# A change to a kernel

A Trainium2 kernel in Tile for eight cores. Each change is traced through the code before it is run; then its result is given, and at the end why.

## The inputs

From the reference program:

~~~python
D_MODEL = 1024
BATCH = 1
SEQ = 1024
DEPTH = 1
N_META = 16
CONF_DIM = D_MODEL
CONF_KERNEL = 31
SSM_EXPAND = 2
D_INNER = SSM_EXPAND * D_MODEL
SSM_HEADDIM = 64
SSM_HEADS = D_INNER // SSM_HEADDIM
SSM_GROUPS = 4
HEADS_PER_GROUP = SSM_HEADS // SSM_GROUPS
D_STATE = 128
SSM_CONV = 7
CHUNK = 128
META_PAD = CHUNK - N_META
XBC_DIM = D_INNER + 2 * SSM_GROUPS * D_STATE
D_FF = -(-8 * D_MODEL // (3 * 256)) * 256
IN_SPLITS = (CONF_DIM, CONF_DIM, D_INNER, D_INNER, SSM_GROUPS * D_STATE, SSM_GROUPS * D_STATE,
             SSM_HEADS, SSM_HEADS, D_MODEL, D_MODEL)
IN_DIM = sum(IN_SPLITS)
EPS = 1e-6
kernel_name = "gated_conformer_bissd_hybrid_block"
_first_inputs = setup_float32
_narrow_inputs = setup_float32
~~~

The reference program's inputs, by name, type and shape, before any split over the cores:

~~~text
x: bfloat16 [1, 1024, 1024]
meta_tokens: bfloat16 [16, 1024]
norm_mix: bfloat16 [1, 1024]
w_in: bfloat16 [1, 1024, 9280]
conv_dw_w: bfloat16 [1, 31, 1024]
conv_dw_b: bfloat16 [1, 1024]
conv_ln_g: bfloat16 [1, 1024]
conv_ln_b: bfloat16 [1, 1024]
conv_out_w: bfloat16 [1, 1024, 1024]
ssm_conv_w: bfloat16 [1, 7, 3072]
ssm_conv_b: bfloat16 [1, 3072]
dt_bias_f: bfloat16 [1, 32]
dt_bias_b: bfloat16 [1, 32]
a_log_f: bfloat16 [1, 32]
a_log_b: bfloat16 [1, 32]
ssm_d: bfloat16 [1, 32]
ssm_norm_w: bfloat16 [1, 2048]
ssm_out_w: bfloat16 [1, 2048, 1024]
w_o: bfloat16 [1, 1024, 1024]
norm_ffn: bfloat16 [1, 1024]
w_gate: bfloat16 [1, 1024, 2816]
w_up: bfloat16 [1, 1024, 2816]
w_down: bfloat16 [1, 2816, 1024]
norm_final: bfloat16 [1024]
~~~

## The kernel

This version passes the check below. Lines that stand in the diff are not repeated here, as marked.

~~~python
import numpy as np
import ml_dtypes
from concourse import mybir
import concourse.bass as bass
from concourse.kernels.custom_comms import mesh
AF = mybir.ActivationFunctionType
OP = mybir.AluOpType
BF = mybir.dt.bfloat16
F32 = mybir.dt.float32
ALL = ("core_a", "core_b", "hbm")
G8 = [list(range(8))]
T = 1040
NEG = -1.0e30
def input_shard_spec():
    return {
        "conv_dw_w": (None, None, ALL),
        "conv_dw_b": (None, ALL),
        "dt_bias_f": (None, ALL),
        "dt_bias_b": (None, ALL),
        "a_log_f": (None, ALL),
        "a_log_b": (None, ALL),
        "ssm_d": (None, ALL),
        "ssm_norm_w": (None, ALL),
    }
def _consts():
    p = np.arange(128)[:, None]
    q = np.arange(128)[None, :]
    tri = np.concatenate([(p <= q), (p >= q), (p > q), (p < q), np.ones((128, 128)), (p == q)], axis=1).astype(np.float32)
    ident = (p == q).astype(np.float32)
# ... lines 30 to 43 stand in the diff
    V, S, P, PE = nc.vector, nc.scalar, nc.gpsimd, nc.tensor
    tri_np, bfc_np = _consts()
    tri_d = nc.inline_tensor(tri_np, name="c_tri")
    bfc_d = nc.inline_tensor(bfc_np, name="c_bf")
    pid = nc.sync.partition_id()
    grp = pid // 2
    from contextlib import ExitStack
    with ExitStack() as es:
        W = es.enter_context(tc.sbuf_pool(name="W", bufs=1))
        X = es.enter_context(tc.sbuf_pool(name="X", bufs=1))
        PS = es.enter_context(tc.psum_pool(name="PS", bufs=8))
        class Reg:
            def __init__(self, pool, start, end):
                self.pool, self.p, self.end, self.start = pool, start, end, start
            def __call__(self, name, shape, dt=BF):
                n = int(np.prod(shape[1:])) * mybir.dt.size(dt)
                n = (n + 31) // 32 * 32
                at = self.p
                self.p += n
                assert self.p <= self.end, (name, self.p, self.end)
                return self.pool.tile(list(shape), dt, name=name, tag=name, offset=at)
        def ps(dt=F32):
# ... lines 66 to 75 stand in the diff
        wt = {}
        for key, w in [("dt", 8), ("gg", 128), ("gv", 128), ("xs", 256), ("B", 128), ("C", 128), ("z", 256), ("gc", 128), ("gs", 128)]:
            wt[key] = R0("w_" + key, [128, 8, w])
        mine = R0("mine", [128, 8, 128])
# ... lines 80 to 99 stand in the diff
        half = R2("half", [128, 8], F32)
        dcol_bf = R2("dcol", [128, 2])
        dtb_bf = R2("dtb", [128, 16])
        D = [R2(f"D{i}", [128, 9, 8], F32) for i in range(8)]
        dec = R2("dec", [128, 9, 8], F32)
        wst = R2("wst", [128, 9, 8], F32)
        Q2 = R2("Q2", [128, 9, 8], F32)
        tri = R2("tri", [128, 768], F32)
        xown = R2("xown", [128, 1024])
        th0 = R2.p
        th = R2("th", [128, 1024])
        vt0 = R2.p
        vT = R2("vT", [128, 8, 264])
        vt1 = R2.p
        vR = R2("vR", [128, 8, 264])
        aR = R2("aR", [128, 8, 128])
        gR = R2("gR", [128, 8, 2, 128])
        mc = R2("mc", [128, 8, 128])
        lns = R2("lns", [128, 4, 128], F32)
        gt0 = R2.p
        VL = R2("VL", [128, 8, 2, 32])
# ... lines 121 to 137 stand in the diff
        nc.scalar.dma_start(out=vrow0[0:8, :], in_=ins["norm_mix"][0].rearrange("(r c) -> r c", c=128))
        nc.scalar.dma_start(out=bfc[:], in_=bfc_d[:, :])
        nc.sync.dma_start(out=xm[0:16], in_=ins["meta_tokens"][:, :])
        def wl(key, o, w, off):
            nc.sync.dma_start(out=wt[key][:, :, o:o + w], in_=win[:, :, bass.ds(off, w)])
        wl("gg", 0, 128, pid * 128 + 1024)
# ... lines 144 to 157 stand in the diff
            ss, rr, r2 = st[:, i:i + 1], st[:, 2 + i:3 + i], st[:, 4 + i:5 + i]
            S.activation(th[:n], t[:n], AF.Square, accum_out=ss[:n])
            V.tensor_scalar(rr[:n], ss[:n], 1.0 / 1024, 1e-6, OP.mult, OP.add)
            P.tensor_tensor(r2[:n], rr[:n], half[:n, 0:1], OP.pow)
            V.tensor_scalar(xsc[:n], t[:n], r2[:n], None, OP.mult)
            pp = ps(BF)
            for k in range(8):
                PE.transpose(pp[:, k * 128:k * 128 + n], xsc[:n, k * 128:(k + 1) * 128], ident[:n, :n])
            V.tensor_tensor(dst, pp[:].rearrange("p (k t) -> p k t", k=8)[:, :, :n],
                            vec0[:].unsqueeze(2).to_broadcast([128, 8, n]), OP.mult)
        pt = ps(BF)
        PE.transpose(pt[:, 0:8], vrow0[0:8, :], ident[0:8, 0:8])
        V.tensor_copy(vec0[:], pt[:, 0:8])
# ... lines 171 to 176 stand in the diff
        def vload(keys, src, n):
            nonlocal rows
            nc.scalar.dma_start(out=vrow[rows:rows + n, :], in_=src)
            for k_, r_ in keys:
                RW[k_] = rows + r_
            rows += n
        sreg = nc.scalar.partition_id()
# ... lines 184 to 194 stand in the diff
        vload([("dwb", 0)], ins["conv_dw_b"][:, :], 1)
        vload([("nf", 0)], ins["norm_ffn"][0].rearrange("(r c) -> r c", c=128), 8)
        vload([("lg", 0)], ins["conv_ln_g"][0].rearrange("(r c) -> r c", c=128), 8)
        vload([("lb", 0)], ins["conv_ln_b"][0].rearrange("(r c) -> r c", c=128), 8)
        vload([("nw", 0)], ins["ssm_norm_w"][0].rearrange("(r c) -> r c", c=128), 2)
        assert rows <= 128
        for i, k in enumerate(["dt_bias_f", "dt_bias_b", "a_log_f", "a_log_b"]):
            nc.scalar.dma_start(out=dtb_bf[:, 4 * i:4 * i + 4], in_=ins[k][0:1, :].to_broadcast([128, 4]))
        nc.scalar.dma_start(out=tri[:], in_=tri_d[:, :])
        sd = ins["ssm_d"][:, :]
        for h in range(4):
            nc.scalar.dma_start(out=dcol_bf[64 * (h % 2):64 * (h % 2) + 64, h // 2:h // 2 + 1],
                                in_=sd[0:1, h:h + 1].to_broadcast([64, 1]))
        pt = ps(BF)
        PE.transpose(pt[:, 0:128], vrow[:], ident)
# ... lines 210 to 223 stand in the diff
        P.memset(VL[:], 0.0)
        P.memset(VR[:], 0.0)
        P.memset(VL[:, :, :, 12:24], 1.0)
        P.memset(VR[:, :, :, 0:12], 1.0)
        nega = smalls[:, 32:40]
        S.activation(nega, dtb_bf[:, 8:16], AF.Exp)
        V.tensor_scalar(nega, nega, -1.0, None, OP.mult)
        SEG = [(16, 512), (528, 512)]
        def proj(w, meta):
            outp = []
            for (s, n) in SEG + ([(0, 16)] if meta else []):
                b = ps()
                for k in range(8):
                    r_ = hn[:, (s - 16) // 128:(s - 16) // 128 + 4, k, :] if n == 512 else hm[:, k, :]
                    o_ = b[:].rearrange("p (r t) -> p r t", r=4) if n == 512 else b[:, :16]
                    mm(o_, w[:, k, :], r_, k == 0, k == 7)
                outp.append((b, s, n))
            return outp
        dps = ps()
        for c in range(9):
            n = 128 if c < 8 else 16
            for k in range(8):
                mm(dps[:n, c * 8:c * 8 + 8], hn[:, c, k, :] if c < 8 else hm[:, k, :], wt["dt"][:, k, :], k == 0, k == 7)
        V.tensor_tensor(D[0][:, 0:8, :], dps[:, 0:64].rearrange("p (c e) -> p c e", c=8),
                        dtb_bf[:, 0:8].unsqueeze(1).to_broadcast([128, 8, 8]), OP.add)
        V.tensor_tensor(D[0][:16, 8, :], dps[:16, 64:72], dtb_bf[:16, 0:8], OP.add)
        V.scalar_tensor_tensor(ab, dr, -1.0, dr, OP.mult, OP.min)
        for (bg, s, n), (bv, _, _) in zip(proj(wt["gg"], True), proj(wt["gv"], True)):
# ... lines 252 to 257 stand in the diff
        V.tensor_scalar(tmp, dtt, 1e-18, None, OP.max)
        S.activation(lnd, tmp, AF.Ln)
        V.tensor_tensor(adt, dtt, nega.unsqueeze(1).to_broadcast([128, 9, 8]), OP.mult)
        for i, w in enumerate([wt["xs"][:, :, 0:128], wt["xs"][:, :, 128:256], wt["B"], wt["C"]]):
            for q, (b, s, n) in enumerate(proj(w, True)):
                if q == 0:
# ... lines 264 to 269 stand in the diff
        a4 = adt.rearrange("p c (d h) -> p c d h", d=2)
        mm(cview[:, :, 0], tri[:, 0:128], a4[:, :, 0], True, True)
        mm(cview[:, :, 1], tri[:, 128:256], a4[:, :, 1], True, True)
        mm(sview[:, :, 0], tri[:, 256:384], a4[:, :, 0], True, True)
        mm(sview[:, :, 1], tri[:, 384:512], a4[:, :, 1], True, True)
        mm(cps[:, 144:216], tri[:, 512:640], adt.rearrange("p c e -> p (c e)"), True, True)
        V.tensor_copy(cumv, cps[:, 0:72].rearrange("p (c e) -> p c e", c=9))
        V.tensor_tensor(sufv, cps[:, 72:144].rearrange("p (c e) -> p c e", c=9), lnd, OP.add)
# ... lines 278 to 289 stand in the diff
            for i in range(3):
                o = dst[:, :, :, off + 4 * i:off + 4 * i + 4]
                sv = src[:, 0:8, :].rearrange("p c (d h) -> p c d h", d=2)
                V.tensor_copy(o, sv)
                if i < 2:
# ... lines 295 to 331 stand in the diff
            b = ps()
            for k in range(8):
                mm(b[:].rearrange("p (r t) -> p r t", r=4), wt["z"][:, k, 128 * j:128 * j + 128], hn[:, 4 * q:4 * q + 4, k, :], k == 0, k == 7)
            S.activation(sz[:, j, s - 16:s - 16 + 512], b[:], AF.Silu)
        def g_unit(gi, q):
            b = ps()
# ... lines 338 to 358 stand in the diff
        rtmp = [RD(f"rtmp{i}", [128, 256]) for i in range(2)]
        V.tensor_tensor(sq[:], aR[:], aR[:], OP.mult)
        b = ps()
        for k in range(8):
            mm(b[:, 0:1], aR[:, k], ones[:, 0:1], k == 0, k == 7)
        for k in range(8):
            mm(b[:, 1:2], sq[:, k], ones[:, 0:1], k == 0, k == 7)
        sc = lns[:, 0, 0:16]
        V.tensor_scalar(sc[:, 0:2], b[:, 0:2], 1.0 / 1024, None, OP.mult)
        V.tensor_tensor(sc[:, 2:3], sc[:, 0:1], sc[:, 0:1], OP.mult)
        V.scalar_tensor_tensor(sc[:, 3:4], sc[:, 1:2], 1e-6, sc[:, 2:3], OP.add, OP.subtract)
        P.tensor_tensor(sc[:, 4:5], sc[:, 3:4], half[:, 0:1], OP.pow)
        identf = tri[:, 640:768]
        V.tensor_scalar(lns[:, 1], identf, sc[:, 0:1], None, OP.mult)
        V.tensor_scalar(lns[:, 2], identf, sc[:, 4:5], None, OP.mult)
        b = ps()
        mm(b[:, 0:256], tri[:, 512:640], lns[:, 1:3].rearrange("p a t -> p (a t)"), True, True)
        V.tensor_tensor(ln[:], aR[:], b[:, 0:128].unsqueeze(1).to_broadcast([128, 8, 128]), OP.subtract)
# ... lines 377 to 382 stand in the diff
            return Pst[:, c + 1, 256:512]
        def rec(E, src, c, d0):
            tmp_ = rtmp[d0]
            E.tensor_tensor(tmp_[:].rearrange("p (h q) -> p h q", h=4), src.rearrange("p (h q) -> p h q", h=4),
                            dec[:, c, 4 * d0:4 * d0 + 4].unsqueeze(2).to_broadcast([128, 4, 64]), OP.mult)
            o = Pst[:, c, 256 * d0:256 * d0 + 256]
            E.tensor_tensor(o, tmp_[:], o, OP.add)
        for c in range(7):
            rec(V, SF(c), c, 0)
        for c in range(6, 0, -1):
            rec(P, SB_(c), c, 1)
        ypb = None
        ssb = ps()
        for c in range(8):
            j0 = 16 + c * 128
            ef, eb, m_, m2, cf, cb = sm[c % 2]
            g = ps()
            mm(g[:, 0:128], cv[:, 2, j0:j0 + 128], cv[:, 3, j0:j0 + 128], True, True)
            gs_ = gsm[c % 2]
            S.activation(gs_[:], g[:, 0:128], AF.Copy)
# ... lines 403 to 420 stand in the diff
            for pr in range(2):
                for step in range(3):
                    for hh in range(2):
                        h = 2 * pr + hh
                        o = ypb[pr][64 * hh:64 * hh + 64, (c % 4) * 128:(c % 4) * 128 + 128]
                        last = 2 if c < 7 else 1
                        if step == 0:
                            mm(o, xbt[:, c, 64 * h:64 * h + 64], m2[:, h], True, False)
                        elif step == 1:
                            mm(o, SF(c)[:, 64 * h:64 * h + 64], cf[:, h], False, last == 1)
                        elif c < 7:
                            mm(o, SB_(c)[:, 64 * h:64 * h + 64], cb[:, h], False, True)
            if c % 4 == 3:
                q0 = (c // 4) * 512
                s0 = 4 * (c // 4)
                for pr in range(2):
                    V.scalar_tensor_tensor(vtmp[pr][:], cv[:, pr, 16 + q0:16 + q0 + 512], dcol_bf[:, pr:pr + 1], ypb[pr][:], OP.mult, OP.add)
                    V.tensor_tensor(vtmp[pr][:], vtmp[pr][:], sz[:, pr, q0:q0 + 512], OP.mult)
                    S.activation(vsq[:, pr], vtmp[pr][:], AF.Square)
                    V.tensor_scalar(vT[:, s0:s0 + 4, 128 * pr:128 * pr + 128], vtmp[pr][:].rearrange("p (s t) -> p s t", s=4), vc("nw", pr), None, OP.mult)
                for s in range(4):
                    for pr in range(2):
                        mm(ssb[:, s0 + s:s0 + s + 1], vsq[:, pr, 128 * s:128 * s + 128], ones[:, 0:1], pr == 0, pr == 1)
                V.tensor_copy(vT[:, s0:s0 + 4, 256], ssb[:, s0:s0 + 4])
                V.tensor_tensor(vT[:, s0:s0 + 4, 257], ssb[:, s0:s0 + 4], vT[:, s0:s0 + 4, 256], OP.subtract)
        mesh.tile_mesh_alltoall_device(tc, vR[:], vT[:], replica_groups=G8)
        for hf in range(2):
            b = ps()
# ... lines 449 to 458 stand in the diff
        RV = Reg(X, vt0, vt1)
# ... lines 460 to 477 stand in the diff
        V.tensor_tensor(rsd[:], ident.unsqueeze(1).to_broadcast([128, 4, 128]), sg4[:, 8:12].unsqueeze(2).to_broadcast([128, 4, 128]), OP.mult)
        rb = ps()
        mm(rb[:], ones, rsd[:].rearrange("p g t -> p (g t)"), True, True)
        S.activation(rsb[:], rb[:].rearrange("p (g t) -> p g t", g=4), AF.Copy)
        for g in range(4):
            V.tensor_tensor(vN[:, 2 * g:2 * g + 2], vR[:, 2 * g:2 * g + 2, 0:256].rearrange("p r (a t) -> p r a t", a=2),
                            rsb[:, g].unsqueeze(1).unsqueeze(1).to_broadcast([128, 2, 2, 128]), OP.mult)
        for hf in range(2):
            b = ps()
# ... lines 487 to 493 stand in the diff
        nc.sync.dma_start(out=wd[:], in_=ins["w_down"][0].rearrange("(k p) n -> p k n", p=128))
        for hf in range(2):
            b = ps()
            for k in range(8):
                mm(b[:], mT[:, k], wo[:, k, 512 * hf:512 * hf + 512], k == 0, k == 7)
            V.scalar_tensor_tensor(h2[:, 512 * hf:512 * hf + 512], b[:], 0.5, xown[:, 512 * hf:512 * hf + 512], OP.mult, OP.add)
            S.activation(hb[:, 512 * hf:512 * hf + 512], h2[:, 512 * hf:512 * hf + 512], AF.Copy)
            pp = ps(BF)
            for k in range(4):
                PE.transpose(pp[:, k * 128:(k + 1) * 128], hb[:, 512 * hf + k * 128:512 * hf + (k + 1) * 128], ident)
            V.tensor_tensor(hT[:, 4 * hf:4 * hf + 4], pp[:, 0:512].rearrange("p (k t) -> p k t", k=4),
                            vec[:, RW["nf"] + 4 * hf:RW["nf"] + 4 * hf + 4].unsqueeze(2).to_broadcast([128, 4, 128]), OP.mult)
        S.activation(hj[:], h2[:], AF.Square, accum_out=s2[:, 0:1])
        V.tensor_scalar(s2[:, 1:2], s2[:, 0:1], 1.0 / 1024, 1e-6, OP.mult, OP.add)
        P.tensor_tensor(s2[:, 2:3], s2[:, 1:2], half[:, 0:1], OP.pow)
        h1 = W.tile([128, 2816], BF, name="h1", tag="h1", offset=49152)
        h1T = W.tile([128, 22, 128], BF, name="h1T", tag="h1T", offset=49152 + 5632)
        def ffn_t(nb):
            o = nb * 512
            n = 512 if nb < 5 else 256
            pp = ps(BF)
# ... lines 515 to 530 stand in the diff
        h3 = W.tile([128, 1024], F32, name="h3", tag="h3", offset=49152 + 11264)
        dn = [ps(), ps()]
        for k in range(22):
            for hf in range(2):
                mm(dn[hf][:], h1T[:, k], wd[:, k, 512 * hf:512 * hf + 512], k == 0, k == 21)
        for hf in range(2):
            V.tensor_tensor(h3[:, 512 * hf:512 * hf + 512], dn[hf][:], h2[:, 512 * hf:512 * hf + 512], OP.add)
        S.activation(hj[:], h3[:], AF.Square, accum_out=s2[:, 3:4])
        V.tensor_scalar(s2[:, 4:5], s2[:, 3:4], 1.0 / 1024, 1e-6, OP.mult, OP.add)
        P.tensor_tensor(s2[:, 5:6], s2[:, 4:5], half[:, 0:1], OP.pow)
        V.scalar_tensor_tensor(fin[:], h3[:], s2[:, 5:6], nfb[:], OP.mult, OP.mult)
        allo = X.tile([128, 8, 1024], BF, name="allo", tag="allo", offset=0)
        mesh.tile_mesh_allgather_device(tc, allo[:], fin[:], "R p f -> S p R f", replica_groups=G8)
        nc.sync.dma_start(out=outs[0][0].rearrange("(r p) f -> p r f", p=128), in_=allo[:])
~~~

## The check

Each version is built for the chip and then run in the instruction-level simulator with its race detector on. The run must end, and the outputs must be finite and agree with the reference within bounds. A version can fail by a data race, a semaphore race, a deadlock, NaN or inf, wrong values, a read of memory that it has not written, or a refusal by the build. The simulator fills memory that was never written with NaN and refuses most reads of bytes that still belong to an earlier tile. Tile gives a tile its slot at its first write; tiles of one tag take their slots in the order in which the code first writes them, while other ready work may be reordered; a deadlock over slots is found when the kernel is built.

## Change 1, to the kernel above

~~~diff
--- before.py
+++ after.py
@@ -30,14 +30,12 @@
     maskf = np.where(p <= q, 0.0, NEG)
     maskb = np.where(p >= q, 0.0, NEG)
     r = np.arange(128)
-    onesA = np.zeros((128, 4, 128), np.float32)
-    for i in range(4):
-        onesA[32 * i + 12:32 * i + 24, i, :] = 1.0
-    blk = np.zeros((128, 4), np.float32)
-    blk[r, r // 32] = 1.0
+    onesE = np.zeros((128, 128), np.float32)
+    onesE[r % 32 >= 24, :] = 1.0
     ind = np.zeros((128, 4), np.float32)
     ind[r, r % 4] = 1.0
-    bfc = np.concatenate([ident, maskf, maskb, np.ones((128, 128)), onesA.reshape(128, 512), blk, ind], axis=1)
+    m32 = (p % 32 == np.arange(32)[None, :]).astype(np.float32)
+    bfc = np.concatenate([ident, maskf, maskb, np.ones((128, 128)), onesE, ind, m32], axis=1)
     return tri, bfc.astype(ml_dtypes.bfloat16)
 def kernel(tc, ins, outs):
     nc = tc.nc
@@ -66,10 +64,13 @@
             return PS.tile([128, 512 if dt == F32 else 1024], dt, name="b", tag="b")
         def mm(out, lhsT, rhs, start, stop):
             return PE.matmul(out, lhsT, rhs, start=start, stop=stop)
-        wcs = W.tile([128, 24, 1024], BF, name="wcs", tag="wcs", offset=0)
-        RW_ = Reg(W, 49152, 65536)
-        sm = [[RW_(f"sm{i}_{k}", [128, 4, 128]) for k in range(6)] for i in range(2)]
-        xw = [RW_(f"xw{i}", [128, 2, 4, 64]) for i in range(2)]
+        wc = W.tile([128, 8, 1024], BF, name="wc", tag="wc", offset=0)
+        RS = Reg(W, 16384, 49152)
+        Ss = [RS(f"Ss{i}", [128, 4, T + 8]) for i in range(3)]
+        Sa = W.tile([128, 4, T + 16], BF, name="Sa", tag="Sa", offset=49152)
+        DR = es.enter_context(tc.tile_pool(name="DR", bufs=1, space=bass.MemoryType.DRAM))
+        da = DR.tile([128, T + 16], BF, name="da", tag="da")
+        dx = [DR.tile([128, T + 8], BF, name=f"dx{i}", tag=f"dx{i}") for i in range(4)]
         R0 = Reg(X, 0, 45056)
         hn = R0("hn", [128, 8, 8, 128])
         hm = R0("hm", [128, 8, 16])
@@ -80,20 +81,25 @@
         xm = R0("xm", [128, 1024])
         xsc = R0("xsc", [128, 1024])
         R1 = Reg(X, 45056, 90112)
-        dgc = R1("dgc", [128, 31, 128])
-        dgs = R1("dgs", [128, 28, 128])
+        stat = R1("stat", [128, 64, 32])
+        rd0 = R1.p
+        Ss.append(R1("Ss3", [128, 4, T + 8]))
+        rd1 = R1.p
         raw0 = R1.p
-        raw = R1("raw", [128, 4, T + 6])
+        raw = R1("raw", [128, 4, T + 8])
         raw1 = R1.p
         apad = R1("apad", [128, T + 16])
         cv = R1("cv", [128, 4, T])
         sz = R1("sz", [128, 2, 1024])
         xbt = R1("xbt", [128, 9, 384])
         R2 = Reg(X, 90112, 147200)
-        bfc = R2("bfc", [128, 1032])
+        bfc = R2("bfc", [128, 676])
         vrow0 = R2("vrow0", [128, 128])
         vrow = R2("vrow", [128, 128])
         vec0 = R2("vec0", [128, 8], F32)
+        wcol = R2("wcol", [128, 64])
+        gsc = R2("gsc", [128, 16])
+        ecum = R2("ecum", [128, 9, 8], F32)
         vec = R2("vec", [128, 128], F32)
         st = R2("st", [128, 16], F32)
         smalls = R2("smalls", [128, 64], F32)
@@ -121,17 +127,17 @@
         VR = R2("VR", [128, 8, 2, 32])
         R2.p = gt0 + 4096
         ssd0 = R2.p
-        L4 = R2("L4", [128, 4, 4, 128])
+        L4 = R2("L4", [128, 4, 128])
         R4 = R2("R4", [128, 4, 4, 128])
         Pst = R2("Pst", [128, 9, 512])
-        ssd1 = R2.p
+        ssd1 = 147200
         ident = bfc[:, 0:128]
         maskf = bfc[:, 128:256]
         maskb = bfc[:, 256:384]
         ones = bfc[:, 384:512]
-        onesA = bfc[:, 512:1024].rearrange("p (i l) -> p i l", i=4)
-        blk = bfc[:, 1024:1028]
-        ind = bfc[:, 1028:1032]
+        onesE = bfc[:, 512:640]
+        ind = bfc[:, 640:644]
+        m32 = bfc[:, 644:676]
         x = ins["x"][0]
         win = ins["w_in"][0].rearrange("(k p) n -> p k n", p=128)
         nc.sync.dma_start(out=xown[:], in_=x[bass.ds(pid * 128, 128), :])
@@ -144,14 +150,12 @@
         wl("gv", 0, 128, pid * 128)
         wl("dt", 0, 4, pid * 4 + 7168)
         wl("dt", 4, 4, pid * 4 + 7200)
-        wl("xs", 0, 256, pid * 256 + 4096)
-        wl("B", 0, 128, grp * 128 + 6144)
-        wl("C", 0, 128, grp * 128 + 6656)
-        wl("z", 0, 256, pid * 256 + 2048)
-        wl("gc", 0, 128, pid * 128 + 7232)
-        wl("gs", 0, 128, pid * 128 + 8256)
-        nc.sync.dma_start(out=wcs[:, 0:8], in_=ins["conv_out_w"][0].rearrange("(k p) n -> p k n", p=128))
-        nc.sync.dma_start(out=wcs[:, 8:24], in_=ins["ssm_out_w"][0].rearrange("(k p) n -> p k n", p=128))
+        ngate = [0]
+        def gate(src):
+            i = ngate[0]
+            ngate[0] += 1
+            nc.sync.dma_start(out=gsc[0:1, i:i + 1], in_=src)
+            return gsc[0:1, i:i + 1]
         V.memset(half[:], -0.5)
         V.memset(vrow[:], 0.0)
         def norm_t(t, n, dst, i):
@@ -171,6 +175,14 @@
         norm_t(xown, 128, mine[:], 0)
         mesh.tile_mesh_allgather_device(tc, hn[:].rearrange("p r k t -> p r (k t)"), mine[:].rearrange("p k t -> p (k t)"),
                                         "R p f -> S p R f", replica_groups=G8)
+        gate(gate(mine[0:1, 0, 0:1]))
+        wl("xs", 0, 256, pid * 256 + 4096)
+        wl("B", 0, 128, grp * 128 + 6144)
+        wl("C", 0, 128, grp * 128 + 6656)
+        wl("gc", 0, 128, pid * 128 + 7232)
+        wl("gs", 0, 128, pid * 128 + 8256)
+        wl("z", 0, 256, pid * 256 + 2048)
+        nc.sync.dma_start(out=wc[:], in_=ins["conv_out_w"][0].rearrange("(k p) n -> p k n", p=128))
         norm_t(xm, 16, hm[:], 1)
         rows = 0
         RW = {}
@@ -184,11 +196,19 @@
         sg2 = sreg // 2
         sw = ins["ssm_conv_w"][0]
         sbias = ins["ssm_conv_b"][0:1, :]
-        vload([("dww", 0)], ins["conv_dw_w"][0], 31)
-        vload([("sw0", 0)], sw[:, bass.ds(sreg * 256, 128)], 7)
-        vload([("sw1", 0)], sw[:, bass.ds(sreg * 256 + 128, 128)], 7)
-        vload([("sw2", 0)], sw[:, bass.ds(sg2 * 128 + 2048, 128)], 7)
-        vload([("sw3", 0)], sw[:, bass.ds(sg2 * 128 + 2560, 128)], 7)
+        dw = ins["conv_dw_w"][0]
+        for q in range(8):
+            nj = 4 if q < 7 else 3
+            nc.scalar.dma_start(out=vrow[4 * q:4 * q + 4, 0:32 * nj].rearrange("g (j c) -> g j c", c=32),
+                                in_=dw[4 * q:4 * q + nj, :].rearrange("j (g c) -> g j c", c=32))
+        for (r0, ng, co) in [(32, 8, sreg * 256), (48, 4, sg2 * 128 + 2048), (56, 4, sg2 * 128 + 2560)]:
+            for q in range(2):
+                nj = 4 - q
+                nc.scalar.dma_start(out=vrow[r0 + ng * q:r0 + ng * q + ng, 0:32 * nj].rearrange("g (j c) -> g j c", c=32),
+                                    in_=sw[4 * q:4 * q + nj, bass.ds(co, 32 * ng)].rearrange("j (g c) -> g j c", c=32))
+        rows = 64
+        def srow(i, q, g):
+            return 32 + q * 8 + 4 * i + g if i < 2 else 32 + 8 * i + 4 * q + g
         vload([("sb0", 0), ("sb1", 1)], sbias[0, bass.ds(sreg * 256, 256)].rearrange("(r c) -> r c", c=128), 2)
         vload([("sb2", 0)], sbias[:, bass.ds(sg2 * 128 + 2048, 128)], 1)
         vload([("sb3", 0)], sbias[:, bass.ds(sg2 * 128 + 2560, 128)], 1)
@@ -210,14 +230,12 @@
         V.tensor_copy(vec[:], pt[:, 0:128])
         def vc(key, j=0):
             return vec[:, RW[key] + j:RW[key] + j + 1]
-        for k in range(31):
-            V.tensor_scalar(dgc[:, k], ident, vc("dww", k), 0.5, OP.mult, OP.mult)
-        for i in range(4):
-            for k in range(7):
-                V.tensor_scalar(dgs[:, i * 7 + k], ident, vc(f"sw{i}", k), None, OP.mult)
+        V.tensor_scalar(wcol[:, 0:32], vec[:, 0:32], 0.5, None, OP.mult)
+        V.tensor_copy(wcol[:, 32:64], vec[:, 32:64])
+        V.tensor_tensor(stat[:], m32.unsqueeze(1).to_broadcast([128, 64, 32]), wcol[:].unsqueeze(2).to_broadcast([128, 64, 32]), OP.mult)
         P.memset(apad[:, T:T + 16], 0.0)
         P.memset(raw[:, :, 0:3], 0.0)
-        P.memset(raw[:, :, T + 3:T + 6], 0.0)
+        P.memset(raw[:, :, T + 3:T + 8], 0.0)
         dr, ab, dtt, lnd, adt, cumv, sufv, tmp = [z_[:] for z_ in D]
         P.memset(dr, -60.0)
         P.memset(vT[:, :, 256:264], 0.0)
@@ -252,6 +270,12 @@
             tt = th[:, (s - 16) % 1024:(s - 16) % 1024 + n] if n == 512 else smalls[:, 16:32]
             S.activation(tt, bg[:, :n], AF.Tanh, scale=0.5)
             V.scalar_tensor_tensor(apad[:, s:s + n], tt, 1.0, bv[:, :n], OP.add, OP.mult)
+        def bounce(dst, dr_, src, w):
+            nc.sync.dma_start(out=dr_[:, :], in_=src)
+            for j in range(4):
+                nc.sync.dma_start(out=dst[32 * j:32 * j + 32, :, 0:w - 3],
+                                  in_=dr_[:, j:j + w - 3].rearrange("(g c) t -> c g t", c=32))
+        bounce(Sa, da, apad[:], T + 16)
         S.activation(ab, ab, AF.Exp)
         S.activation(ab, ab, AF.Ln, bias=1.0)
         V.scalar_tensor_tensor(dtt, dr, 0.0, ab, OP.max, OP.add)
@@ -264,6 +288,7 @@
                     S.activation(raw[:, i, 3 + s:3 + s + n], b[:, :n], AF.Copy)
                 else:
                     V.tensor_copy(raw[:, i, 3 + s:3 + s + n], b[:, :n])
+            bounce(Ss[i], dx[i], raw[:, i], T + 8)
         cps = ps()
         cview = cps[:, 0:72].rearrange("p (c d h) -> p c d h", c=9, d=2)
         sview = cps[:, 72:144].rearrange("p (c d h) -> p c d h", c=9, d=2)
@@ -278,12 +303,14 @@
         V.tensor_tensor(Q2[:], lnd, cumv, OP.subtract)
         S.activation(dec[:], cps[:, 144:216].rearrange("p (c e) -> p c e", c=9), AF.Exp)
         S.activation(wst[:], sufv, AF.Exp)
+        S.activation(ecum[:], cps[:, 0:72].rearrange("p (c e) -> p c e", c=9), AF.Exp)
         aC = X.tile([128, 1024], BF, name="aC", tag="aC", offset=th0)
         for hf in range(2):
             b = ps()
-            for k in range(31):
-                o = 512 * hf + 1 + k
-                mm(b[:], dgc[:, k], apad[:, o:o + 512], k == 0, k == 30)
+            for q in range(8):
+                for g in range(4):
+                    PE.matmul(b[32 * g:32 * g + 32, :], lhsT=stat[:, 4 * q + g, :], rhs=Sa[:, g, 512 * hf + 1 + 4 * q:512 * hf + 513 + 4 * q],
+                              start=q == 0, stop=q == 7, tile_position=(0, 32 * g))
             S.activation(aC[:, 512 * hf:512 * hf + 512], b[:], AF.Identity, bias=vc("dwb"))
         mesh.tile_mesh_alltoall_device(tc, aR[:], aC[:].rearrange("p (s t) -> p s t", s=8), replica_groups=G8)
         def split(dst, off, src):
@@ -295,37 +322,17 @@
                     V.tensor_tensor(sv, sv, o, OP.subtract)
         split(VL, 0, Q2[:])
         split(VR, 12, cumv)
+        ec = ecum[:, 0:8, :].rearrange("p c (d h) -> p c d h", d=2)
+        V.tensor_copy(VR[:, :, :, 24:28], ec)
+        V.tensor_tensor(VR[:, :, :, 28:32], ec, VR[:, :, :, 24:28], OP.subtract)
         tl, tr = ps(BF), ps(BF)
         for j in range(4):
             PE.transpose(tl[:, j * 128:(j + 1) * 128], VL[:, 2 * j:2 * j + 2].rearrange("p c d r -> p (c d r)"), ident)
             PE.transpose(tr[:, j * 128:(j + 1) * 128], VR[:, 2 * j:2 * j + 2].rearrange("p c d r -> p (c d r)"), ident)
+        V.tensor_copy(L4[:], tl[:, 0:512].rearrange("p (j s) -> p j s", j=4))
         for j in range(4):
-            V.tensor_tensor(L4[:, j], tl[:, j * 128:(j + 1) * 128].unsqueeze(1).to_broadcast([128, 4, 128]),
-                            blk.unsqueeze(2).to_broadcast([128, 4, 128]), OP.mult)
             V.tensor_tensor(R4[:, j], tr[:, j * 128:(j + 1) * 128].unsqueeze(1).to_broadcast([128, 4, 128]),
                             ind.unsqueeze(2).to_broadcast([128, 4, 128]), OP.mult)
-        for i in range(4):
-            for (s, n) in SEG + ([(0, 16)] if i < 3 else []):
-                b = ps()
-                for k in range(7):
-                    mm(b[:, :n], dgs[:, i * 7 + k], raw[:, i, s + k:s + k + n], k == 0, k == 6)
-                S.activation(cv[:, i, s:s + n], b[:, :n], AF.Silu, bias=vc(f"sb{i}"))
-        chunks = [8, 0, 1, 2, 3, 4, 5, 6, 7]
-        def state1(c):
-            n = 128 if c < 8 else 16
-            j0 = 16 + c * 128 if c < 8 else 0
-            b = ps(BF)
-            for i in range(3):
-                PE.transpose(b[:n, i * 128:(i + 1) * 128], cv[:, i, j0:j0 + n], ident)
-            V.tensor_copy(xbt[:n, c, :], b[:n, 0:384])
-            w_ = xw[c % 2]
-            P.tensor_tensor(w_[:n], xbt[:n, c, 0:256].rearrange("p (h q) -> p h q", h=4).unsqueeze(1).to_broadcast([n, 2, 4, 64]),
-                            wst[:n, c, :].rearrange("p (d h) -> p d h", d=2).unsqueeze(3).to_broadcast([n, 2, 4, 64]), OP.mult)
-        def state2(c):
-            n = 128 if c < 8 else 16
-            b2 = ps()
-            mm(b2[:], xbt[:n, c, 256:384], xw[c % 2][:n].rearrange("p d h q -> p (d h q)"), True, True)
-            S.activation(Pst[:, c, :], b2[:], AF.Copy)
         gT = X.tile([128, 8, 2, 128], BF, name="gT", tag="gT", offset=gt0)
         def z_unit(j, q):
             s = SEG[q][0]
@@ -338,21 +345,25 @@
             for k in range(8):
                 mm(b[:].rearrange("p (r t) -> p r t", r=4), wt[["gc", "gs"][gi]][:, k, :], hn[:, 4 * q:4 * q + 4, k, :], k == 0, k == 7)
             S.activation(gT[:, 4 * q:4 * q + 4, gi, :], b[:].rearrange("p (a b) -> p a b", a=4), AF.Tanh, scale=0.5)
-        units = [lambda: g_unit(0, 0), lambda: g_unit(0, 1), lambda: g_unit(1, 0), lambda: g_unit(1, 1),
-                 lambda: z_unit(0, 0), lambda: z_unit(0, 1), lambda: z_unit(1, 0), lambda: z_unit(1, 1), lambda: None]
-        for i, c in enumerate(chunks):
-            state1(c)
-            units[i]()
-            state2(c)
-            if i == 3:
-                mesh.tile_mesh_alltoall_device(tc, gR[:].rearrange("p s g t -> p s (g t)"), gT[:].rearrange("p s g t -> p s (g t)"), replica_groups=G8)
-        wg = X.tile([128, 8, 2816], BF, name="wg", tag="wg", offset=0)
-        nc.sync.dma_start(out=wg[:], in_=ins["w_gate"][0].rearrange("(k p) n -> p k n", p=128))
+        for gi in range(2):
+            for q in range(2):
+                g_unit(gi, q)
+        mesh.tile_mesh_alltoall_device(tc, gR[:].rearrange("p s g t -> p s (g t)"), gT[:].rearrange("p s g t -> p s (g t)"), replica_groups=G8)
+        for i in range(4):
+            for (s, n) in SEG + ([(0, 16)] if i < 3 else []):
+                b = ps()
+                for q in range(2):
+                    for g in range(4):
+                        PE.matmul(b[32 * g:32 * g + 32, :n], lhsT=stat[:, srow(i, q, g), :], rhs=Ss[i][:, g, s + 4 * q:s + 4 * q + n],
+                                  start=q == 0, stop=q == 1, tile_position=(0, 32 * g))
+                S.activation(cv[:, i, s:s + n], b[:, :n], AF.Silu, bias=vc(f"sb{i}"))
+        wso = W.tile([128, 16, 1024], BF, name="wso", tag="wso", offset=16384)
+        nc.sync.dma_start(out=wso[:], in_=ins["ssm_out_w"][0].rearrange("(k p) n -> p k n", p=128))
         RR = Reg(X, raw0, raw1)
         ln = RR("ln", [128, 8, 128])
         sq = RR("sq", [128, 8, 128])
         aN = RR("aN", [128, 8, 128])
-        RD = Reg(X, 45056, 45056 + 7936)
+        RD = Reg(X, rd0, rd1)
         gsm = [RD(f"gsm{i}", [128, 128]) for i in range(2)]
         vtmp = [RD(f"vtmp{i}", [128, 512]) for i in range(2)]
         vsq = RD("vsq", [128, 2, 512])
@@ -377,6 +388,32 @@
         V.tensor_tensor(ln[:], ln[:], b[:, 128:256].unsqueeze(1).to_broadcast([128, 8, 128]), OP.mult)
         for k in range(8):
             S.activation(aN[:, k], ln[:, k], AF.Silu, scale=vc("lg", k), bias=vc("lb", k))
+        RW_ = Reg(W, 49152, 65536)
+        sm = [[RW_(f"sm{i}_{k}", [128, 4, 128]) for k in range(6)] for i in range(2)]
+        xw = [RW_(f"xw{i}", [128, 2, 4, 64]) for i in range(2)]
+        chunks = [8, 0, 1, 2, 3, 4, 5, 6, 7]
+        def state1(c):
+            n = 128 if c < 8 else 16
+            j0 = 16 + c * 128 if c < 8 else 0
+            b = ps(BF)
+            for i in range(3):
+                PE.transpose(b[:n, i * 128:(i + 1) * 128], cv[:, i, j0:j0 + n], ident)
+            V.tensor_copy(xbt[:n, c, :], b[:n, 0:384])
+            w_ = xw[c % 2]
+            P.tensor_tensor(w_[:n], xbt[:n, c, 0:256].rearrange("p (h q) -> p h q", h=4).unsqueeze(1).to_broadcast([n, 2, 4, 64]),
+                            wst[:n, c, :].rearrange("p (d h) -> p d h", d=2).unsqueeze(3).to_broadcast([n, 2, 4, 64]), OP.mult)
+        def state2(c):
+            n = 128 if c < 8 else 16
+            b2 = ps()
+            mm(b2[:], xbt[:n, c, 256:384], xw[c % 2][:n].rearrange("p d h q -> p (d h q)"), True, True)
+            S.activation(Pst[:, c, :], b2[:], AF.Copy)
+        units = [lambda: z_unit(0, 0), lambda: z_unit(0, 1), lambda: z_unit(1, 0), lambda: z_unit(1, 1)] + [lambda: None] * 5
+        for i, c in enumerate(chunks):
+            state1(c)
+            units[i]()
+            state2(c)
+        wg = X.tile([128, 8, 2816], BF, name="wg", tag="wg", offset=0)
+        nc.sync.dma_start(out=wg[:], in_=ins["w_gate"][0].rearrange("(k p) n -> p k n", p=128))
         def SF(c):
             return Pst[:, 8 if c == 0 else c - 1, 0:256]
         def SB_(c):
@@ -403,18 +440,18 @@
             j = c // 2
             for d0, e_, msk, cc in [(0, ef, maskf, cf), (1, eb, maskb, cb)]:
                 i = (c % 2) * 2 + d0
+                r0 = 32 * i
+                R_ = R4[r0:r0 + 32, j].rearrange("p h l -> p (h l)")
                 b = ps()
-                R_ = R4[:, j].rearrange("p h l -> p (h l)")
                 mm(b[:], ident, msk.unsqueeze(1).to_broadcast([128, 4, 128]), True, False)
-                mm(b[:], L4[:, j, i], R_, False, True)
+                PE.matmul(b[:], lhsT=L4[r0:r0 + 32, j], rhs=R_, start=False, stop=True, tile_position=(r0, 0))
                 S.activation(e_[:], b[:].rearrange("p (h l) -> p h l", h=4), AF.Exp)
                 if d0 == 1 and c == 7:
                     continue
                 b = ps()
-                mm(b[:], onesA[:, i], R_, True, True)
-                S.activation(cc[:], b[:].rearrange("p (h l) -> p h l", h=4), AF.Exp)
-                V.tensor_tensor(cc[:], cc[:], cv[:, 3, j0:j0 + 128].unsqueeze(1).to_broadcast([128, 4, 128]), OP.mult)
-            V.tensor_tensor(m_[:], ef[:], eb[:], OP.add)
+                PE.matmul(b[:], lhsT=onesE[r0:r0 + 32, :], rhs=R_, start=True, stop=True, tile_position=(r0, 0))
+                V.tensor_tensor(cc[:], b[:].rearrange("p (h l) -> p h l", h=4), cv[:, 3, j0:j0 + 128].unsqueeze(1).to_broadcast([128, 4, 128]), OP.mult)
+            P.tensor_tensor(m_[:], ef[:], eb[:], OP.add)
             V.tensor_tensor(m2[:], m_[:], gs_[:].unsqueeze(1).to_broadcast([128, 4, 128]), OP.mult)
             if c % 4 == 0:
                 ypb = [ps(), ps()]
@@ -449,10 +486,11 @@
             for dt4 in range(4):
                 dd = 4 * hf + dt4
                 for k in range(8):
-                    mm(b[:, dt4 * 128:dt4 * 128 + 128], wcs[:, k, dd * 128:dd * 128 + 128], aN[:, k], k == 0, k == 7)
+                    mm(b[:, dt4 * 128:dt4 * 128 + 128], wc[:, k, dd * 128:dd * 128 + 128], aN[:, k], k == 0, k == 7)
             V.scalar_tensor_tensor(mc[:, 4 * hf:4 * hf + 4], gR[:, 4 * hf:4 * hf + 4, 0, :], 1.0, b[:].rearrange("p (s t) -> p s t", s=4), OP.add, OP.mult)
         wo = W.tile([128, 8, 1024], BF, name="wo", tag="wo", offset=49152)
         wu = X.tile([128, 8, 2816], BF, name="wu", tag="wu", offset=45056)
+        gate(vR[0:1, 0, 0:1])
         nc.sync.dma_start(out=wo[:], in_=ins["w_o"][0].rearrange("(k p) n -> p k n", p=128))
         nc.sync.dma_start(out=wu[:], in_=ins["w_up"][0].rearrange("(k p) n -> p k n", p=128))
         RB = Reg(X, ssd0, ssd1)
@@ -460,18 +498,18 @@
         RG = Reg(X, gt0, gt0 + 4096)
         nfb = RB("nfb", [128, 1024])
         h2 = RB("h2", [128, 1024], F32)
+        hb = RB("hb", [128, 1024])
+        hT = RB("hT", [128, 8, 128])
+        sg0 = RB.p
         vN = RB("vN", [128, 8, 2, 128])
         mT = RB("mT", [128, 8, 128])
-        hb = RB("hb", [128, 1024])
-        hT = RB("hT", [128, 8, 128])
         hj = X.tile([128, 1024], BF, name="hj", tag="hj", offset=th0)
-        sg = [RG(f"sg{i}", [128, 512]) for i in range(2)]
         fin = RG("fin", [128, 1024])
         rsd = RV("rsd", [128, 4, 128])
         rsb = RV("rsb", [128, 4, 128])
         sg4 = RV("sg4", [128, 16], F32)
         s2 = RV("s2", [128, 8], F32)
-        nc.sync.dma_start(out=nfb[:], in_=ins["norm_final"][:].unsqueeze(0).to_broadcast([128, 1024]))
+        nc.scalar.dma_start(out=nfb[:], in_=ins["norm_final"][:].unsqueeze(0).to_broadcast([128, 1024]))
         V.tensor_reduce(sg4[:, 0:4], vR[:, :, 256:258].rearrange("p (g r) e -> p g r e", g=4), mybir.AxisListType.XY, OP.add)
         V.tensor_scalar(sg4[:, 4:8], sg4[:, 0:4], 1.0 / 512, 1e-6, OP.mult, OP.add)
         P.tensor_tensor(sg4[:, 8:12], sg4[:, 4:8], half[:, 0:4], OP.pow)
@@ -487,7 +525,7 @@
             for dt4 in range(4):
                 dd = 4 * hf + dt4
                 for k in range(16):
-                    mm(b[:, dt4 * 128:dt4 * 128 + 128], wcs[:, 8 + k, dd * 128:dd * 128 + 128], vN[:, k // 2, k % 2], k == 0, k == 15)
+                    mm(b[:, dt4 * 128:dt4 * 128 + 128], wso[:, k, dd * 128:dd * 128 + 128], vN[:, k // 2, k % 2], k == 0, k == 15)
             V.scalar_tensor_tensor(mT[:, 4 * hf:4 * hf + 4], gR[:, 4 * hf:4 * hf + 4, 1, :], 1.0, b[:].rearrange("p (s t) -> p s t", s=4), OP.add, OP.mult)
             V.tensor_tensor(mT[:, 4 * hf:4 * hf + 4], mT[:, 4 * hf:4 * hf + 4], mc[:, 4 * hf:4 * hf + 4], OP.add)
         wd = W.tile([128, 22, 1024], BF, name="wd", tag="wd", offset=0)
@@ -515,16 +553,20 @@
             for q in range(n // 128):
                 PE.transpose(pp[:, q * 128:(q + 1) * 128], h1[:, o + q * 128:o + (q + 1) * 128], ident)
             S.activation(h1T[:, 4 * nb:4 * nb + n // 128], pp[:, :n].rearrange("p (a t) -> p a t", t=128), AF.Copy)
-        for nb in range(6):
+        sg = X.tile([128, 2816], BF, name="sg", tag="sg", offset=sg0)
+        def ff(w, nb):
             o = nb * 512
             n = 512 if nb < 5 else 256
-            bg, bu = ps(), ps()
+            b_ = ps()
             for k in range(8):
-                mm(bg[:, :n], hT[:, k], wg[:, k, o:o + n], k == 0, k == 7)
-            for k in range(8):
-                mm(bu[:, :n], hT[:, k], wu[:, k, o:o + n], k == 0, k == 7)
-            S.activation(sg[nb % 2][:, :n], bg[:, :n], AF.Silu, scale=s2[:, 2:3])
-            V.scalar_tensor_tensor(h1[:, o:o + n], bu[:, :n], s2[:, 2:3], sg[nb % 2][:, :n], OP.mult, OP.mult)
+                mm(b_[:, :n], hT[:, k], w[:, k, o:o + n], k == 0, k == 7)
+            return b_, o, n
+        for nb in range(6):
+            bg, o, n = ff(wg, nb)
+            S.activation(sg[:, o:o + n], bg[:, :n], AF.Silu, scale=s2[:, 2:3])
+        for nb in range(6):
+            bu, o, n = ff(wu, nb)
+            V.scalar_tensor_tensor(h1[:, o:o + n], bu[:, :n], s2[:, 2:3], sg[:, o:o + n], OP.mult, OP.mult)
             if nb:
                 ffn_t(nb - 1)
         ffn_t(5)
~~~

### Trace

1. Hunks, in order.
 - Constants: `onesA`/`blk` give way to `onesE` and `m32`; `bfc` is 128·5+4+32 = 676 columns.
 - W: `wc` at 0, three `Ss` from 16384, `Sa` at 49152, DRAM tiles `da` and `dx`. X: `stat`, `Ss3`, `raw` at T+8. R2: `wcol`, `gsc`, `ecum`, a smaller `L4`.
 - Loads move behind `gate`, and conv weights arrive in `vrow` rows 0 to 63.
 - `stat` replaces the diagonal matrices; `bounce` makes shifted copies; both convolutions use column tiles.
 - `VR` rows 24:32, `L4`, the row-tiled matmuls and `m_` on P.
 - State chunks move after the layer norm. `wso`, `wg`, `gate(vR…)`, RB layout, `nfb` on the scalar queue, and the FFN loop is split.

2. Space.
 - R2: bfc 1376, vrow0+vrow 512, vec0 32, wcol 128, gsc 32, ecum 288, vec 512, st 64, smalls 256, half+dcol+dtb 96, D 2304, dec+wst+Q2 864, tri 3072, xown 2048: 11584. Then th 2048, vT 4224, vR 4224, aR 2048, gR 4096, mc 2048, lns 2048 reach 32320; +4096 gives ssd0 = 90112+36416 = 126528. L4 1024, R4 4096, Pst 9216 end at 140864, below 147200.
 - RB: 2048+4096+2048+2048+4096+2048 = 16384, ending at 142912.
 - R1: 4096+8384+8384+2112+8320+4096+6912 = 42304 of 45056.
 - RS: 3·8384 = 25152 of 32768. Sa takes 8448 from 49152; RW_ takes 12288+2048 = 14336 of 16384. RD needs at least 512+2048+2048+1024 = 5632 of 8384. All fit.

3. Overlaid tiles: is an old tile read after its successor is written?
 - `wso` (16384–49152) covers Ss0 to Ss2, whose last reads are the SSM conv matmuls just above it.
 - `RW_` covers `Sa`, last read by the depthwise conv. RD covers Ss3, last read by i=3 of the SSM conv.
 - RR covers `raw`; its last readers are now the `bounce` DMAs, earlier in the code.
 - `wg` covers hn and wt; z units are the last readers and now run in the chunk loop directly above `wg`.
 - `wd` (0–45056) covers `wc` and `wso`, and is written after the `mT` loop. `wu` covers the conv area and aN, after the `mc` loop read aN.
 - `sg` at ssd0+10240, 5632 bytes, covers vN and part of mT; both are read before the FFN.
 - No cycle appears in code order.

4. Weight layout. For dw, row 4q+g, column 32j+c holds w[4q+j, 32g+c]. After the transpose, `stat[32j+c, 4q+g, c']` is that weight where c = c'. At q=7, nj=3, so columns 96:128 of rows 28–31 stay at the value of `V.memset(vrow[:], 0.0)`, and tap 31 is zero. The 0.5 factor is kept in `wcol[:, 0:32]`. SSM: i=1, q=1, g=3 gives srow 32+8+4+3 = 47, the last row of the block of eight groups at 40. i=2 starts at 48 and i=3 at 56, matching the loads. Rows then total 64+4+1+24+2 = 95, within 128.

5. Shifted copies. `Sa[32j+c, g, t] = apad[32g+c, t+j]`. The rhs starts at 512hf+1+4q, so tap 4q+j reads apad at 512hf+1+k, the old index. The last slice ends at 512+513+28 = 1053, and columns 0:w-3 = 0:1053 are written. For `Ss`, the last end is 528+4+512 = 1044, and 1045 are written. Are all sources written? apad 0:T comes from the gate loop and T:T+16 from the memset. raw has 0:3, 3:T+3 and T+3:T+8. DRAM is written whole by `out=dr_[:, :]` before the four reads. Both are Tile tiles, so the RAW edge is tracked, and the semaphore wait that the Trainium skill (DMA page) demands between dependent DMAs is generated. The SBUF destination has partitions in dim 0 only; the g and t steps stay in the row.

6. Column tiles. Four groups share one bank, with `start=q == 0` for each g. Does the start of g=1 clear g=0? Each output occupies one quadrant, 32g to 32g+31. The Trainium skill (PSUM) states that the clear covers the bank × written quadrants and that groups in different quadrants are independent; it also allows different column tiles in one bank. K=128 from partition 0 and output start 32g match `tile_position=(0, 32 * g)`. Closed.

7. Row tiles. VL's transpose puts (c%2, d, r) at partition 32(2(c%2)+d)+r, so r0 = 32i selects the right block and `blk` is not needed. lhsT and rhs both start at r0, out at 0: position (r0, 0). Rows 24:32 of VL stay 0 after `P.memset(VL[:], 0.0)`. VR there is exp of a cumulative sum of non-positive terms, finite, so the product adds nothing to the mask exponent. `onesE` picks rows 24–31; `ind` keeps 24+h and 28+h, the high and low halves of `ecum`. The result is exp(cum) on all partitions, as the old Exp of three summed parts, to about 16 bits. `cc` takes one PSUM input on V, which is legal; `m_` on P is all SBUF.

8. Row-tile hazard: the full-height identity matmul and then the 32-row tile write the same bank. The Trainium skill (TensorE) says matmuls start and end in program order, and the PSUM page's measured collision is between different row tiles of one tiling mode. Here the first matmul occupies every row group, r0's included, so the pair is not two disjoint row tiles. The bits are already set in all four quadrants, so `start=False` adds. The next r0 goes to another `ps()` tile. What the skill does not say is how a full tile followed by a partial one is judged; a residue remains.

9. `ecum` reads cps before `split` changes cumv, and cumv is a copy anyway. VR[24:28] is rounded first, then the difference is written to 28:32; both precede the transposes. `L4` gets all four j in one copy of 512 columns.

10. Gates. `gate(gate(mine…))` copies one element to gsc[0], then gsc[0] to gsc[1]; every source is written (mine by `norm_t`). `gate(vR…)` follows the all-to-all that writes vR. Can the sync queue stall a collective that it waits for? The data waits point only backwards in code, and the loads behind the gate feed later work only. `nfb` waits for L4/R4 to be released by the chunk loop, also earlier.

11. PSUM slots. Every `ff` bank is freed by a Silu or multiply needing s2, which needs only h2 and no later bank. In the first FFN loop six of eight slots may be held at once, without a cycle. `sg` columns o:o+n are written in the first loop before the second reads them. `gT` is complete after four `g_unit` calls before its all-to-all. `xw`, `sm`, `sz`, `xbt` and `Pst` are all written before use after the move.

12. Weighing: indices, sums, release orders and operand starts all agree. The riskiest new access is the row-tiled accumulation onto the identity matmul's bank; it closes on `mm(b[:], ident, …, True, False)` occupying all row groups with PE order. Next is the DRAM bounce, closed by tracked tiles. The forecast is a pass, with some doubt about the mixed tile sizes.

Verdict before the run: it passes the check (chance of passing: 80 in 100).

### Result

The version passed the check.

## Why change 1 passed

A near version read memory that it had not written, or went out of bounds:

~~~text
concourse.bass_interp.WorkerFailure: Worker process crashed during simulation: 1 (exit code 1), 2 (exit code 1), 3 (exit code 1), 4 (exit code 1), 5 (exit code 1), 6 (exit code 1), 7 (exit code 1), 8 (exit code 1)
Worker 1 raised RuntimeError: Attempt to read data for sbuf tensor Ss0_106 (id: 7) accessed memory that's partially uninitialized
(The other workers' errors are in this exception's `raised`, and on stderr.)
~~~

From that version to this one:

~~~diff
--- before.py
+++ after.py
@@ -71,5 +71,5 @@
         DR = es.enter_context(tc.tile_pool(name="DR", bufs=1, space=bass.MemoryType.DRAM))
         da = DR.tile([128, T + 16], BF, name="da", tag="da")
-        dx = [DR.tile([128, T + 6], BF, name=f"dx{i}", tag=f"dx{i}") for i in range(4)]
+        dx = [DR.tile([128, T + 8], BF, name=f"dx{i}", tag=f"dx{i}") for i in range(4)]
         R0 = Reg(X, 0, 45056)
         hn = R0("hn", [128, 8, 8, 128])
@@ -87,5 +87,5 @@
         rd1 = R1.p
         raw0 = R1.p
-        raw = R1("raw", [128, 4, T + 6])
+        raw = R1("raw", [128, 4, T + 8])
         raw1 = R1.p
         apad = R1("apad", [128, T + 16])
@@ -236,5 +236,5 @@
         P.memset(apad[:, T:T + 16], 0.0)
         P.memset(raw[:, :, 0:3], 0.0)
-        P.memset(raw[:, :, T + 3:T + 6], 0.0)
+        P.memset(raw[:, :, T + 3:T + 8], 0.0)
         dr, ab, dtt, lnd, adt, cumv, sufv, tmp = [z_[:] for z_ in D]
         P.memset(dr, -60.0)
@@ -289,5 +289,5 @@
                 else:
                     V.tensor_copy(raw[:, i, 3 + s:3 + s + n], b[:, :n])
-            bounce(Ss[i], dx[i], raw[:, i], T + 6)
+            bounce(Ss[i], dx[i], raw[:, i], T + 8)
         cps = ps()
         cview = cps[:, 0:72].rearrange("p (c d h) -> p c d h", c=9, d=2)
~~~

The riskiest place is the width of the shifted copies. `bounce` writes `dst[32 * j:32 * j + 32, :, 0:w - 3]` and nothing beyond. The SSM convolution reads `Ss[i][:, g, s + 4 * q:s + 4 * q + n]`; with s=528, q=1, n=512 that is columns 532 to 1043, so 1044 columns must be written.

In this version w is T+8 = 1048, and 1045 are written. The source is complete too: `raw[:, :, 0:3]` and `raw[:, :, T + 3:T + 8]` are set by memset, and the projection fills the 1040 between.

In the near version w was T+6 = 1046, so only columns 0 to 1042 were written. Column 1043 was read unwritten. The message names `Ss0` as "partially uninitialized", which is this one column per row. On partitions 96 to 127 it is tap 7, whose weight is zero because `vrow` was cleared and q=1 loads three taps. A zero weight does not make the read legal, and zero times NaN is NaN.

The rule comes from the message and the check: every byte that a matmul reads must have been written. The depthwise copy holds likewise: its last read ends at 1053, and T+16−3 = 1053.

The trace in hindsight. Step 5 decided it: "the last end is 528+4+512 = 1044, and 1045 are written". The recount agrees, and its list of written parts of `raw` is complete.

Step 8's "The bits are already set in all four quadrants, so" rests on the identity matmul; it covers 128 partitions and 512 columns, so the words hold.

Step 8 left one doubt, a full tile followed by a 32-row tile in one bank. The simulator raised nothing; for the chip, the support is that the collision measured on the PSUM page is between different row tiles of one tiling mode, and a full tile followed by a 32-row tile is not that pair.

Step 10 rested on Tile's tracked dependencies, and the build found no cycle.

To carry over. When a convolution is regrouped into padded taps over shifted copies, compare the last column read by the last tap group with the last column the copies write, zero-weighted taps included.
